# A change to a kernel

A Trainium2 kernel in Tile. Each change is traced through the code before it is run; then its result is given, and at the end why.

## The inputs

From the reference program:

~~~python
D_MODEL = 1024
BATCH = 1
SEQ = 256
DEPTH = 1
HEAD_DIM = 64
SB_HEADS = 8
MB_HEADS = 8
SB_WIDTH = SB_HEADS * HEAD_DIM
MB_WIDTH = MB_HEADS * HEAD_DIM
SB_QBLOCK = 128
MB_BLOCK = 256
MB_TOPK = 3
MB_QCHUNK = 64
REL_BUCKETS = 32
REL_MAX_DIST = 128
IN_WIDTH = 3 * SB_WIDTH + 3 * MB_WIDTH + 2 * D_MODEL
N_EXPERTS = 64
N_GROUPS = 8
TOPK_GROUPS = 4
TOPK_EXPERTS = 8
EXPERT_FF = 256
SHARED_FF = 256
ROUTED_SCALE = 2.5
MOE_ROW_BLOCK = 256
N_MOD = 6
EPS = 1e-6
NEG = -1e30
D_CONV = D_MODEL
CONV_WIDTH = 3
MLA_HEADS = 8
QK_NOPE = 128
QK_ROPE = 64
V_HEAD = 128
Q_LORA = 256
KV_LORA = 128
ROPE_THETA = 10000.0
Q_BLOCK = 128
MEM_LEN = 256
MEM_HEADS = 4
MEM_HEAD_DIM = D_MODEL // MEM_HEADS
N_EXPERTS_2 = 16
EXPERT_FF_2 = 1024
CAPACITY_FACTOR = 2
IN_COLS = 3 * D_CONV + Q_LORA + KV_LORA + QK_ROPE + 2 * D_MODEL
_drawn_inputs = setup_inputs
def setup_inputs(seed=0):
    out = dict(first_inputs(seed))
    for name, value in second_inputs(seed + 1).items():
        if name != "x":
            out[name + "_2"] = value
    return out
def setup_inputs(seed=0):
    import zlib
    import numpy as np
    out = dict(_drawn_inputs(seed))
    spreads = {}
    factors = {'norm_mix_g_2': 2.917,
     'conv_b_2': 4.249,
     'q_norm_g_2': 8.0,
     'kv_norm_g_2': 8.0,
     'b_gate_2': 8.0,
     'norm_mem_g_2': 8.0,
     'norm_memkv_g_2': 8.0,
     'norm_moe_g_2': 10.209,
     'norm_final_g_2': 8.031}
    for name, (base, spread) in spreads.items():
        noise = np.random.default_rng([zlib.crc32(name.encode()), seed]).standard_normal(out[name].shape)
        drawn = base * np.exp(spread * noise) if base else spread * noise
        out[name] = __import__('jax').numpy.asarray(drawn.astype(out[name].dtype))
    for name, factor in factors.items():
        out[name] = (out[name] * factor).astype(out[name].dtype)
    return out
~~~

## The kernel

This version passes the check below. Parts that the changes do not touch are left out, as marked.

~~~python
import math
from collections import deque
from contextlib import ExitStack, nullcontext
import numpy as np
import concourse.bass as bass
import concourse.tile as tile
from concourse import mybir
from concourse.masks import make_identity
F32 = mybir.dt.float32
F32R = mybir.dt.float32r
BF16 = mybir.dt.bfloat16
I32 = mybir.dt.int32
AF = mybir.ActivationFunctionType
ALU = mybir.AluOpType
AX = mybir.AxisListType.X
PSUM = bass.MemoryType.PSUM
DRAM = bass.MemoryType.DRAM
P = 128
T = 256
D = 1024
KD = D // P
# ... lines 22 to 38 stand in the diff
            out.append(g)
    return out
GROUP_PAIRS = _group_pairs()
TAP = None
def tap(nc, name, ap):
    if TAP is not None and name in TAP:
        nc.sync.dma_start(TAP[name], ap)
def body(tc, I, out):
    nc = tc.nc
    ctx = ExitStack()
    const = ctx.enter_context(tc.tile_pool(name="const", bufs=1))
    dram = ctx.enter_context(tc.tile_pool(name="dram", bufs=1, space=DRAM))
# ... lines 51 to 54 left out
    def bank(tag="d"):
        return banks["pool"].tile([P, 512], F32, name="ps_" + tag, tag=tag, bufs=banks["bufs"][tag])
    def big(slot, shape, dt, name):
        return const.tile(shape, dt, name=name, tag=f"m{slot}")
# ... lines 59 to 65 left out
    lanes = deque()
    def ring_tile():
        w = big(lanes[0], [P, 2048], F32, "w")
        lanes.rotate(-1)
        return w
    def add_lanes(*ids):
        lanes.extend(ids)
    def drop_lanes(*ids):
        for i in ids:
            lanes.remove(i)
    def load(src):
        w = ring_tile()
        w = w[:, :src.shape[-1]]
        nc.sync.dma_start(w, src)
        return w
    def cload(name, shape, dt=F32, eng=None):
        t = const.tile(shape, dt, name="c_" + name)
        (eng or nc.scalar).dma_start(t, I[name])
        return t
    vec = cload("vec", list(I["vec"].shape), eng=nc.sync)
    xT = big(0, [P, KD, T], F32, "xT")
    def col(name, n):
        o = VEC[name]
        return vec[:, o:o + n]
    ident = const.tile([P, P], F32, name="ident")
    make_identity(nc, ident)
# ... lines 92 to 96 left out
    nc.vector.tensor_add(ident2, ident[:, :64], ident[:, 64:])
    ident32 = const.tile([P, 32], F32, name="ident32")
    nc.vector.tensor_add(ident32, ident2[:, :32], ident2[:, 32:])
    iota = col("iota", P)
    iotac = col("iotac", 1)
    slotc = lambda n: col("iotac" if n == 1 else f"slot{n}", 1)
    own = lambda n: col(f"own{n}", 2 * n)
    before = const.tile([P, T], BF16, name="before")
    nc.gpsimd.memset(before, 1.0)
    nc.gpsimd.affine_select(out=before, in_=before, pattern=[[1, T]], base=0, channel_multiplier=-1,
                            compare_op=ALU.is_gt, fill=0.0)
    after = const.tile([64, 64], F32, name="after")
    nc.gpsimd.memset(after, 1.0)
    nc.gpsimd.affine_select(out=after, in_=after, pattern=[[-1, 64]], base=0, channel_multiplier=1,
                            compare_op=ALU.is_gt, fill=0.0)
# ... lines 112 to 114 left out
    def squares(pool, acc, src, ks, scale=None, eng=None):
        for k in ks:
            sq = acc if k == 0 else pool.tile([P, T], F32, name="sq", tag="t1", bufs=5)
            last = nc.scalar.activation(sq, src[:, k], AF.Square, scale=1.0 if scale is None else scale[:, k:k + 1])
            if k:
                (eng or nc.gpsimd).tensor_add(acc, acc, sq)
        return last
    def token_sums(acc):
        ps = bank("t")
# ... lines 124 to 126 left out
    def rsqrt_of(pool, ms, width, after=None):
# ... lines 128 to 138 left out
        nc.scalar.activation(y, y, AF.Exp, scale=-0.5)
# ... lines 140 to 146 left out
        ps = bank(tag)
# ... lines 148 to 151 left out
    def order(late, early):
        tc.add_manual_dep(late.ins, early.ins.name,
# ... lines 154 to 167 left out
    def split(src, hi, lo, eng=nc.vector):
# ... lines 169 to 195 left out
        def chunk(self, w, nk, ncols, eng=nc.vector):
# ... lines 197 to 226 left out
    mem_k = big(1, [P, KD, T], F32, "mem_k")
# ... lines 228 to 237 left out
    def ada(ps, u, first, last, pair):
        for half in range(2):
            w = load(I["w_ada"][2 * pair + half]).rearrange("p (k n) -> p k n", k=4)
            for j in range(4):
                mm = nc.tensor.matmul(ps[32 * j:32 * j + 32], scz[:, 4 * half + j, 31 - u:63 - u], w[:, j],
# ... lines 243 to 254 left out
    hm = big(2, [P, KD, T], F32, "hm")
# ... lines 256 to 270 left out
    rmc = const.tile([P, 2], F32, name="rmc")
# ... lines 272 to 296 left out
    for i in range(4):
        mm = ada(ps_a, i, i == 0, i == 3, i)
# ... lines 299 to 305 left out
    bias = big(11, [P, 8, 256], F32, "bias")
    for i in range(4):
        ps = bank("t")
# ... lines 309 to 323 left out
    caprow = const.tile([1, 64], F32, name="caprow")
    nc.gpsimd.dma_start(caprow, I["caprow"])
    qk = {}
    for nm, slot in (("sb", 3), ("mb", 4)):
# ... lines 328 to 375 left out
    def scores(lhs, rhs, n, i0, l0, nl, r0, nr, stop=True):
# ... lines 377 to 383 left out
    def softplus(ps, nq, name):
# ... lines 385 to 387 left out
        nc.scalar.activation(t, t, AF.Exp, scale=-1.0)
        nc.scalar.activation(t, t, AF.Ln, bias=1.0)
        sp = (keep() if nq == P else spl()).rearrange("p (h q) -> p h q", q=nq)
        nc.vector.scalar_tensor_tensor(sp.rearrange("p h q -> p (h q)"), f, 0.0, t, op0=ALU.max, op1=ALU.add)
        nc.gpsimd.affine_select(out=sp, in_=sp, pattern=[[0, 512 // nq], [1, nq]], base=0, channel_multiplier=-1,
                                compare_op=ALU.is_gt, fill=0.0)
        return sp
    def stick(ps, nq):
        a = (keep() if nq == P else aTs()).rearrange("p (h q) -> p h q", q=nq)
        nc.scalar.activation(a, ps, AF.Exp)
        nc.gpsimd.affine_select(out=a, in_=a, pattern=[[0, 512 // nq], [1, nq]], base=0, channel_multiplier=-1,
                                compare_op=ALU.is_gt, fill=0.0)
        return a
    def av(nm, v, j, a0, a1):
        ps = bank("t").rearrange("p (a t) -> p a t", a=2)
# ... lines 403 to 429 left out
    def mb_p(n, i0, qb):
        nk = P * (qb + 1)
        pss = scores(qk["q_mb"], qk["k_mb"], n, i0, qb * P, P, 0, nk)
        ps_ = []
        for r in range(2):
            s = pa.tile([P, n, nk], F32, name="mb_s", tag="t512", bufs=3)
            nc.vector.tensor_add(s, pss[r], bias[:, 2 * i0 + r:2 * (i0 + n - 1) + r + 1:2, T - nk:])
            m = pa.tile([P, n], F32, name="mb_m", tag="mbm", bufs=4)
            nc.vector.reduce_max(m, s, axis=AX)
            nc.vector.tensor_scalar(m, m, -1.0, 0.0, op0=ALU.mult, op1=ALU.add)
            l = pa.tile([P, n], F32, name="mb_l", tag="mbl", bufs=4)
            for i in range(n):
                nc.scalar.activation(s[:, i], s[:, i], AF.Exp, bias=m[:, i:i + 1], accum_out=l[:, i:i + 1])
            nc.vector.reciprocal(l, l)
            p = (keep() if nk == P else spl()).rearrange("p (h q) -> p h q", h=n)
            for i in range(n):
                nc.gpsimd.tensor_scalar(p[:, i], s[:, i], l[:, i:i + 1], 0.0, op0=ALU.mult, op1=ALU.add)
            ps_.append(p)
# ... lines 448 to 450 left out
    for j in range(2):
        p1 = mb_p(2, 2 * j, 1)
        a0 = []
        for r in range(2):
            ps = bank("t").rearrange("p (h q) -> p h q", h=2)
            for i in range(2):
                nc.tensor.transpose(ps[:, i, :P], p0[r][:, 2 * j + i], ident)
                nc.tensor.transpose(ps[:, i, P:], p1[r][:, i, :P], ident)
            a = aTs().rearrange("p (h q) -> p h q", h=2)
            nc.vector.tensor_copy(a, ps)
            a0.append(a)
        ps = bank("t").rearrange("p (h q) -> p h q", h=4)
        for r in range(2):
            for i in range(2):
                nc.tensor.transpose(ps[:, 2 * r + i], p1[r][:, i, P:], ident)
# ... lines 466 to 472 stand in the diff
        g_chunk(sg_sb[:, 2 * c:2 * c + 2], c, raw=True)
        more_ada()
    nc.scalar.activation(sg_sb, sg_sb, AF.Sigmoid)
    ada_cols(ps_a2, 4, 8)
    A2 = const.tile([P, KD], F32, name="A2")
    nc.vector.scalar_tensor_tensor(A2, mod[:, 4], 1.0, col("norm2_g", KD), op0=ALU.add, op1=ALU.mult)
    B2 = mod[:, 3]
    ps = bank("t")
# ... lines 481 to 494 left out
    for c in range(2):
        gts = []
        for u in range(2):
            gts.append(gmb().rearrange("p (a t) -> p a t", a=2))
# ... lines 499 to 505 left out
    b2row = big(6, [P, D], F32, "b2row")
    for q in range(2):
        ps = bank("t")
        for k in range(4):
            nc.tensor.matmul(ps[:, k * P:(k + 1) * P], B2[:, 4 * q + k:4 * q + k + 1].to_broadcast([P, P]), ident,
                             start=True, stop=True)
        nc.vector.tensor_copy(b2row[:, q * 512:(q + 1) * 512], ps)
    hx = big(7, [P, KD, T + 1], F32, "hx")
    nc.vector.tensor_copy(hx[:, :, T], B2)
    h2 = hx[:, :, :T]
    acc = pa.tile([P, T], F32, name="acc", tag="acc", bufs=2)
    ps_lg = bank("s")
    for c in range(4):
        def ev_x(j, ps):
            for a in range(2):
                k = 2 * c + a
                nc.vector.scalar_tensor_tensor(xT[:, k], ps[:, a], mod[:, 2, k:k + 1], xT[:, k],
                                               op0=ALU.mult, op1=ALU.add)
        SP.feat(I["w_out"][c], m_hi, m_lo, 256, KD, ev_x)
        squares(pa, acc, xT, (2 * c, 2 * c + 1), eng=nc.vector if c == 3 else nc.gpsimd)
        for k in (2 * c, 2 * c + 1):
            r = 64 * (k % 2)
            nc.tensor.matmul(ps_lg[r:r + 64, :T], wra[:, k], xT[:, k], start=(k < 2), stop=(k >= KD - 2),
# ... lines 529 to 538 stand in the diff
    lgT = pa.tile([P, T], F32, name="lgT")
    nc.vector.tensor_copy(lgT, ps_lg[:, :T])
    ps = bank("t").rearrange("p (b e) -> p b e", b=2)
    score = const.tile([P, 2, 64], F32, name="score")
    for b in range(2):
        nc.tensor.matmul(ps[:, b, :64], lgT[:, b * P:(b + 1) * P], ident2, start=True, stop=True)
        nc.vector.scalar_tensor_tensor(score[:, b], ps[:, b, :64], r2[:, b:b + 1], b0, op0=ALU.mult, op1=ALU.add)
    r2row = rows(const.tile([P, T], F32, name="r2row"), r2)
    b1.close()
    b2 = ExitStack()
    open_banks(b2, "b2", d=1, t=2, g=1, u=1, y=2, c=1)
# ... lines 550 to 562 stand in the diff
    for b in range(2):
        for q in range(2):
            s = slice(q * 512, (q + 1) * 512)
            t = pe.tile([P, 512], F32, name="htt", tag="yy")
            nc.scalar.activation(t, raws[2 * b + q], AF.Copy, scale=r2c[:, b:b + 1])
# ... lines 568 to 589 left out
    nc.vector.tensor_scalar(gn, gm, 1.0, -NEG, op0=ALU.subtract, op1=ALU.mult)
# ... lines 591 to 603 left out
    nc.vector.tensor_copy(selb, sel)
    cc = pm.tile([64, 1], F32, name="cc")
    ps = bank("t").rearrange("p (u e) -> p u e", u=2)
    for b in range(2):
# ... lines 608 to 616 stand in the diff
    nc.vector.tensor_scalar(same, crow, cc, 0.0, op0=ALU.is_equal, op1=ALU.add)
    nc.vector.tensor_mul(same, same, after)
    nc.vector.tensor_add(gtr, gtr, same)
    pos = pm.tile([64, 1], F32, name="pos")
    nc.vector.reduce_sum(pos, gtr, axis=AX)
    perm = pm.tile([64, 64], F32, name="perm")
    nc.vector.tensor_scalar(perm, iota[:64, :64], pos, 0.0, op0=ALU.is_equal, op1=ALU.add)
    permb = pm.tile([64, 64], BF16, name="permb")
    nc.vector.tensor_copy(permb, perm)
    ec = pm.tile([64, 2, 32], F32, name="ec")
    nc.vector.tensor_copy(ec[:, 0], iotac[:64].to_broadcast([64, 32]))
    nc.vector.tensor_copy(ec[:, 1], cc.to_broadcast([64, 32]))
    ps = bank("t").rearrange("p (u n) -> p u n", u=2)
    for u in range(2):
        idx_pe = nc.tensor.matmul(ps[:32, u, :64], ec[:, u], perm, start=True, stop=True)
# ... lines 632 to 637 left out
    ws = pm.tile([P, 2], F32, name="ws")
    nc.vector.reduce_sum(ws, wt, axis=AX)
    nc.vector.reciprocal(ws, ws)
    for b in range(2):
        nc.vector.tensor_scalar(wt[:, b], wt[:, b], ws[:, b:b + 1], 2.5, op0=ALU.mult, op1=ALU.mult)
    ps = bank("t")
    nc.tensor.matmul(ps[:64, :T], selb[:, 0], before, start=True, stop=False)
    nc.tensor.matmul(ps[:64, P:T], selb[:, 1], before[:, :P], start=False, stop=True)
    ps2 = bank("t").rearrange("p (u t) -> p u t", u=2)
# ... lines 647 to 652 stand in the diff
    rkT = pm.tile([64, T], F32, name="rkT")
    nc.vector.scalar_tensor_tensor(rkT, ps[:64, :T], 1.0, selT, op0=ALU.add, op1=ALU.mult)
    nc.vector.tensor_scalar(rkT, rkT, 1.0, 0.0, op0=ALU.subtract, op1=ALU.add)
    rkTb = pm.tile([64, T], BF16, name="rkTb")
    nc.vector.tensor_copy(rkTb, rkT)
    over = pm.tile([1, 64], F32, name="over")
    nc.vector.tensor_tensor(over, cso, caprow, op=ALU.is_gt)
    flag = pm.tile([1, 1], F32, name="flag")
    nc.vector.reduce_max(flag, over, axis=AX)
    flagi = pm.tile([1, 1], I32, name="flagi")
    nc.vector.tensor_copy(flagi, flag)
# ... lines 664 to 732 stand in the diff
        src = tensor[bass.ds(reg, 1)] if half is None else tensor[bass.ds(reg, 1), half]
        issued.append(nc.sync.dma_start(w, src.rearrange("e p n -> p (e n)")).ins)
# ... lines 735 to 741 stand in the diff
            cap = P // n
            for b in range(2):
                g_dve[:] = [nc.vector.tensor_tensor(
                    G[:, b, g].rearrange("p (e s) -> p e s", e=n),
                    iota[:, None, :cap].to_broadcast([P, n, cap]),
                    rkS[:, b, i0:i0 + n, None].to_broadcast([P, n, cap]), op=ALU.is_equal)]
        return G
    def expert_pair(groups, G):
        xg = big(xgs[0], [P, KD, 2 * P], F32, "xg")
        xgs.rotate(1)
# ... lines 752 to 759 left out
            nc.scalar.copy(xg[:, 2 * q:2 * q + 2], ps)
        for g, (i0, n) in enumerate(groups):
            expert_group(i0, n, G[:, :, g], xg[:, :, g * P:(g + 1) * P])
    def expert_group(i0, n, G, xg):
# ... lines 764 to 770 stand in the diff
        ps = bank("t")
        for j in range(n):
            c = permb[:, i0 + j:i0 + j + 1]
            nc.tensor.matmul(ps[cap * j:cap * (j + 1), :T],
# ... lines 775 to 777 left out
        nc.vector.tensor_scalar(S, ps[:, :T], slotc(n), 0.0, op0=ALU.is_equal, op1=ALU.add)
        ps = bank("t")
        for b in range(2):
            nc.tensor.matmul(ps[:, :2 * n], G[:, b], wS[:, b, i0:i0 + n].rearrange("p e u -> p (e u)"),
                             start=(b == 0), stop=(b == 1))
        wsl = pe.tile([P, 1], F32, name="wsl", tag="wsl")
        if n > 1:
            wm = pe.tile([P, 2 * n], F32, name="wm", tag="wm")
            nc.vector.tensor_mul(wm, ps[:, :2 * n], own(n))
            nc.vector.reduce_sum(wsl, wm, axis=AX)
        else:
# ... lines 789 to 803 stand in the diff
        nc.vector.scalar_tensor_tensor(act, pg[:, 256:], wsl, sl, op0=ALU.mult, op1=ALU.mult)
        pt = bank("t")
        for f in range(2):
# ... lines 807 to 813 stand in the diff
        for h in range(2):
            py = bank("y")
            for f in range(2):
                for j in range(n):
                    nc.tensor.matmul(py[cap * j:cap * (j + 1)], aT[:, f, cap * j:cap * (j + 1)],
                                     wd[j][:, f, h * 512:(h + 1) * 512], start=(f == 0), stop=(f == 1), **tp(j))
            split(py, yh[:, h * 512:(h + 1) * 512], yl[:, h * 512:(h + 1) * 512])
        for q in range(KD // 2):
# ... lines 822 to 826 left out
            if i0 == GROUP_PAIRS[0][0][0]:
                nc.vector.tensor_copy(y1[:, 2 * q:2 * q + 2], ps)
            else:
                nc.vector.tensor_add(y1[:, 2 * q:2 * q + 2], ps, y1[:, 2 * q:2 * q + 2])
    G = slots(GROUP_PAIRS[0])
# ... lines 832 to 859 stand in the diff
        h2 = big(xgs[0], [P, KD, T], F32, "h2")
        for k in range(KD):
            nc.vector.scalar_tensor_tensor(h2[:, k], xT[:, k], A2[:, k:k + 1], r2row, op0=ALU.mult, op1=ALU.mult)
            nc.scalar.activation(h2[:, k], h2[:, k], AF.Identity, bias=B2[:, k:k + 1])
        with tc.For_i(0, 64, 1) as e:
            wc = pe.tile([P, 2], F32, name="wc", tag="wsl2")
            nc.sync.dma_start(wc, wov_d[bass.ds(e, 1)].rearrange("e (b p) -> p (e b)", p=P))
            ws = [eload(I["w_gu"], e, half).rearrange("p (k n) -> p k n", k=4) for half in range(2)]
            wd = eload(I["w_down_e"], e, None).rearrange("p (f n) -> p f n", f=2)
            aT = pe.tile([P, 2, T], F32, name="aTf", tag="yy")
            for b in range(2):
                pg = bank("u")
                for k in range(KD):
                    nc.tensor.matmul(pg, h2[:, k, b * P:(b + 1) * P], ws[k // 4][:, k % 4],
                                     start=(k == 0), stop=(k == KD - 1))
                sl = pe.tile([P, 256], F32, name="slf", tag="sl")
                nc.scalar.activation(sl, pg[:, :256], AF.Silu)
                act = pe.tile([P, 256], F32, name="actf", tag="act")
                nc.vector.scalar_tensor_tensor(act, pg[:, 256:], wc[:, b:b + 1], sl, op0=ALU.mult, op1=ALU.mult)
                pt = bank("t").rearrange("p (f s) -> p f s", f=2)
                for f in range(2):
                    nc.tensor.transpose(pt[:, f, :P], act[:, f * P:(f + 1) * P], ident)
                nc.vector.tensor_copy(aT[:, :, b * P:(b + 1) * P], pt[:, :, :P])
            for q in range(KD // 2):
                ps = bank("c").rearrange("p (a t) -> p a t", a=2)
                for a in range(2):
                    k = 2 * q + a
                    for f in range(2):
                        nc.tensor.matmul(ps[:, a], wd[:, f, k * P:(k + 1) * P], aT[:, f], start=(f == 0),
                                         stop=(f == 1))
                nc.vector.tensor_add(y1[:, 2 * q:2 * q + 2], ps, y1[:, 2 * q:2 * q + 2])
    del issued[:]
    for gp in GROUP_PAIRS[FB:]:
        expert_pair(gp, slots(gp))
    tap(nc, "y1", y1)
# ... lines 895 to 901 stand in the diff
    nc.gpsimd.dma_start(cos2, I["cos"])
    sin2 = pb.tile([P, T], F32, name="sin2")
    nc.gpsimd.dma_start(sin2, I["sin"])
    fg = col("final_g", KD)
    fgm = pb.tile([P, KD], F32, name="fgm")
    nc.vector.tensor_mul(fgm, fg, col("norm_mix_g", KD))
    h_hi = big(8, [P, KD, T], F32R, "h_hi")
    h_lo = big(9, [P, KD, T], F32R, "h_lo")
    def scaled_split(k, g):
        nc.scalar.activation(h_hi[:, k], xT[:, k], AF.Copy, scale=g[:, k:k + 1])
        nc.vector.scalar_tensor_tensor(h_lo[:, k], xT[:, k], g[:, k:k + 1], h_hi.bitcast(F32)[:, k],
                                       op0=ALU.mult, op1=ALU.subtract)
    for k in range(KD):
        nc.vector.scalar_tensor_tensor(xT[:, k], y1[:, k], mod[:, 5, k:k + 1], xT[:, k], op0=ALU.mult, op1=ALU.add)
        scaled_split(k, fgm)
    acc, acc2 = [pb.tile([P, T], F32, name="acc", tag="acc", bufs=2) for _ in range(2)]
    squares(pb, acc, xT, range(KD))
    last = squares(pb, acc2, xT, range(KD), scale=fg, eng=nc.vector)
    r1 = rsqrt_of(pb, token_sums(acc), D, last)
    m2 = pb.tile([P, 2], F32, name="m2")
    nc.vector.tensor_mul(m2, r1, r1)
    nc.vector.tensor_mul(m2, m2, token_sums(acc2))
    r12 = rsqrt_of(pb, m2, D)
# ... lines 925 to 953 left out
    def conv():
        for c in range(4):
# ... lines 956 to 959 left out
            def ev_v(j, ps):
# ... lines 961 to 963 left out
                for a in range(2):
                    k = 2 * c + a
                    cw = lambda u: col("conv_w", 24)[:, 8 * u + k:8 * u + k + 1]
                    y = yc[:, a]
                    nc.scalar.activation(y, vp[:, a, 1:T + 1], AF.Identity, scale=cw(1),
                                         bias=col("conv_b", KD)[:, k:k + 1])
                    nc.vector.scalar_tensor_tensor(y, vp[:, a, 0:T], cw(0), y, op0=ALU.mult, op1=ALU.add)
                    nc.vector.scalar_tensor_tensor(y, vp[:, a, 2:T + 2], cw(2), y, op0=ALU.mult, op1=ALU.add)
# ... lines 972 to 977 left out
            yield
            SP.feat(I["w_in2"][8 + c], h_hi, h_lo, 256, KD, ev_v)
            yield
            SP.feat(I["w_in2"][4 + c], h_hi, h_lo, 256, KD, ev_gb)
            yield
    cv = conv()
    for _ in range(2):
        next(cv)
    def low_norm(src, g, nk, width, into):
        r = rstd_of(pb, src, nk, width)
        for k in range(nk):
            hk = pb.tile([P, T], F32, name="hk", tag="t1", bufs=5)
            nc.vector.scalar_tensor_tensor(hk, src[:, k], g[:, k:k + 1], r, op0=ALU.mult, op1=ALU.mult)
# ... lines 991 to 993 left out
    cq_hi, cq_lo = low_norm(cq, col("q_norm_g", 2), 2, 256, (low[:, 0:2], low[:, 2:4]))
    ck_hi, ck_lo = low_norm(ckv, col("kv_norm_g", 1), 1, 128, (low[:, 4:5], low[:, 5:6]))
    next(cv)
# ... lines 997 to 999 left out
    v_ml = big(13, [P, 2, D], F32, "v_ml")
# ... lines 1001 to 1003 left out
    wk = load(I["w_ukv"])
# ... lines 1005 to 1010 left out
    def softmax(pool, ps, scale):
        m = pool.tile([P, 2], F32, name="sm_m", tag="smm", bufs=4)
        nc.vector.reduce_max(m, ps, axis=AX)
        nc.vector.tensor_scalar(m, m, -scale, 0.0, op0=ALU.mult, op1=ALU.add)
        l = pool.tile([P, 2], F32, name="sm_l", tag="sml", bufs=4)
        p = tsm().rearrange("p (b n) -> p b n", b=2)
        for b in range(2):
            nc.scalar.activation(p[:, b], ps[:, b], AF.Exp, bias=m[:, b:b + 1], scale=scale,
                                 accum_out=l[:, b:b + 1])
        nc.vector.reciprocal(l, l)
        for b in range(2):
            nc.gpsimd.tensor_scalar(p[:, b], p[:, b], l[:, b:b + 1], 0.0, op0=ALU.mult, op1=ALU.add)
        return p
    def flipped(p):
        pt = bank("t").rearrange("p (c q) -> p c q", c=2)
        for c in range(2):
            for b in range(2):
                nc.tensor.transpose(pt[:, c, b * P:(b + 1) * P], p[:, b, c * P:(c + 1) * P], ident)
# ... lines 1029 to 1031 left out
    for h in range(8):
        ps = bank("s").rearrange("p (b n) -> p b n", b=2)
# ... lines 1034 to 1038 left out
        next(cv, None)
# ... lines 1040 to 1044 left out
    for _ in cv:
        pass
    r1r = rows(pb.tile([P, T], F32, name="r1r"), r1)
    for k in range(KD):
        nc.vector.scalar_tensor_tensor(xT[:, k], xT[:, k], fg[:, k:k + 1], r1r, op0=ALU.mult, op1=ALU.mult)
    tap(nc, "xmid", xT)
# ... lines 1051 to 1056 stand in the diff
        def ev_sg(dst, c0):
            def f(j, ps):
                nc.vector.tensor_mul(dst, ps, rb)
                for a in range(2):
                    nc.scalar.activation(dst[:, a], dst[:, a], AF.Sigmoid,
                                         bias=col("b_gate", 16)[:, c0 + a:c0 + a + 1])
# ... lines 1063 to 1073 left out
    add_lanes(7, 20)
# ... lines 1075 to 1077 left out
    for c in range(4):
        def ev(j, ps):
            nc.vector.tensor_add(xT[:, 2 * c:2 * c + 2], ps, xT[:, 2 * c:2 * c + 2])
            for k in (2 * c, 2 * c + 1):
                scaled_split(k, col("norm_mem_g", KD))
# ... lines 1083 to 1085 left out
    add_lanes(11, 12)
    rm = rsqrt_of(pb, token_sums(acc), D, last)
# ... lines 1088 to 1091 left out
    def mem_scores(h):
        ps = bank("s").rearrange("p (b n) -> p b n", b=2)
        for b in range(2):
            for u in range(2):
                nc.tensor.matmul(ps[:, b], qm[:, 2 * h + u, b * P:(b + 1) * P], mem_k[:, 2 * h + u],
                                 start=(u == 0), stop=(u == 1))
        return softmax(pb, ps, 1.0 / 16.0)
    def mem_out(h, p):
        a = flipped(p)
        po = bank("t").rearrange("p (u q) -> p u q", u=2)
        for u in range(2):
            for c in range(2):
                nc.tensor.matmul(po[:, u], mem_v[:, c, (2 * h + u) * P:(2 * h + u + 1) * P], a[:, c],
# ... lines 1105 to 1123 left out
    for c in range(4):
# ... lines 1125 to 1127 left out
        squares(pb, acc, xT, (2 * c, 2 * c + 1), eng=nc.vector if c == 3 else nc.gpsimd)
        for k in (2 * c, 2 * c + 1):
            nc.scalar.activation(h3[:, k], xT[:, k], AF.Copy, scale=col("norm_moe_g", KD)[:, k:k + 1])
# ... lines 1131 to 1135 left out
    nc.vector.tensor_copy(r3, rsqrt_of(pb, token_sums(acc), D))
# ... lines 1137 to 1140 left out
    ps = bank("t").rearrange("p (b e) -> p b e", b=2)
# ... lines 1142 to 1148 left out
    pm = b4.enter_context(tc.tile_pool(name="pm2", bufs=1))
# ... lines 1150 to 1152 left out
    nc.vector.reduce_max(mx, lg2, axis=AX)
# ... lines 1154 to 1161 left out
    ps = bank("t")
# ... lines 1163 to 1185 left out
    ps = bank("t").rearrange("p (b e) -> p b e", b=2)
# ... lines 1187 to 1190 left out
    G = big(15, [P, 2, E2, C2E], F32R, "G2")
# ... lines 1192 to 1198 left out
    ps = bank("t").rearrange("p (q n) -> p q n", q=4)
# ... lines 1200 to 1207 left out
    nc.vector.reduce_sum(wqs, wq, axis=AX)
    ps = bank("t").rearrange("p (e q) -> p e q", e=4)
# ... lines 1210 to 1229 left out
        ps = bank("g")
# ... lines 1231 to 1237 left out
        ps = bank("t")
# ... lines 1239 to 1259 left out
        py = bank("y")
# ... lines 1261 to 1284 left out
    r = rstd_of(pm, xT, KD, D, table=True, fast=True)
    of = big(10, [P, KD, T], F32, "of")
    for k in range(KD):
        nc.vector.scalar_tensor_tensor(of[:, k], xT[:, k], col("norm_final_g", KD)[:, k:k + 1], r,
                                       op0=ALU.mult, op1=ALU.mult)
# ... lines 1290 to 1297 left out
def _chunks(w, nk, ncols, pmajor):
    n = w.shape[1]
    w = w.reshape(P, nk, n) if pmajor else w.reshape(nk, P, n).transpose(1, 0, 2)
    return np.ascontiguousarray(
        w.reshape(P, nk, n // ncols, ncols).transpose(2, 0, 1, 3).reshape(n // ncols, P, nk * ncols))
def _t5_tables():
    dist = 255 - np.arange(384)
    n = np.maximum(dist, 0)
    nf = np.maximum(n, 1).astype(np.float32)
    large = 16 + (np.log(nf / np.float32(16)) / np.float32(math.log(8.0)) * np.float32(16)).astype(np.int32)
    b = np.where(n < 16, n, np.minimum(large, 31))
    oneh = (b[None, :] == np.arange(32)[:, None]) & (dist >= 0)[None, :]
    mask = np.where(dist >= 0, 0.0, NEG).astype(np.float32)
    return oneh.astype(np.float32), np.ascontiguousarray(np.broadcast_to(mask, (8, 384)))
def _rope_tables():
    inv = 1.0 / (np.float32(10000.0) ** (np.arange(0, 64, 2, dtype=np.float32) / np.float32(64)))
    ang = inv.astype(np.float32)[:, None] * np.arange(T, dtype=np.float32)[None]
    c, s = np.cos(ang), np.sin(ang)
    return (np.ascontiguousarray(np.concatenate([c, c, c, c]).astype(np.float32)),
            np.ascontiguousarray(np.concatenate([-s, s, -s, s]).astype(np.float32)))
def layout(inp):
    g = {k: np.asarray(v) for k, v in inp.items()}
    o = {}
    o["xT"] = np.ascontiguousarray(g["x"][0].T).reshape(P, KD, T)
    cols = []
    def addv(name, a):
        VEC[name] = sum(c.shape[1] for c in cols)
        cols.append(a)
    addv("c", g["c"][0].reshape(P, KD))
    addv("b_ada", g["b_ada"][0].reshape(6, P, KD).transpose(1, 0, 2).reshape(P, 48))
    for nm in ("norm1_g", "norm2_g"):
        addv(nm, g[nm][0].reshape(P, KD))
    addv("final_g", g["final_g"].reshape(P, KD))
    for nm in ("norm_mix_g", "norm_mem_g", "norm_memkv_g", "norm_moe_g"):
        addv(nm, g[nm + "_2"][0].reshape(P, KD))
    addv("norm_final_g", g["norm_final_g_2"].reshape(P, KD))
    addv("q_norm_g", g["q_norm_g_2"][0].reshape(2, P).T)
    addv("kv_norm_g", g["kv_norm_g_2"][0].reshape(1, P).T)
    addv("conv_w", g["conv_w_2"][0].reshape(24, P).T)
    addv("conv_b", g["conv_b_2"][0].reshape(KD, P).T)
    addv("b_gate", g["b_gate_2"][0].reshape(16, P).T)
    o["memT"] = np.ascontiguousarray(g["mem_2"][0].T).reshape(P, KD, T)
    w2 = g["w_in_2"][0]
    w2 = np.concatenate([w2[:, :3520], w2[:, 3456:3520], w2[:, 3520:]], axis=1)
# ... lines 1342 to 1349 left out
    o["w_ukv"] = np.ascontiguousarray(ukv.transpose(0, 2, 1, 3)).reshape(P, 2048)
    o["cos"], o["sin"] = _rope_tables()
    o["w_mem_q"] = _chunks(g["w_mem_q_2"][0], KD, 256, True)
    o["w_mem_kv"] = _chunks(g["w_mem_kv_2"][0], KD, 256, True)
    o["w_mem_out"] = _chunks(_perm_out(g["w_mem_out_2"][0]), KD, 256, False)
    o["w_router2"] = np.ascontiguousarray(g["w_router_2"][0].reshape(P, KD, 16))
    gu = np.stack([g["w_exp_gate_2"][0].reshape(16, P, KD, 4, 256), g["w_exp_up_2"][0].reshape(16, P, KD, 4, 256)],
                  axis=4)
    o["w_gu2"] = np.ascontiguousarray(gu.transpose(0, 2, 1, 3, 4, 5)).reshape(16, KD, P, 2048)
    o["w_down2"] = np.ascontiguousarray(
        _perm_out(g["w_exp_down_2"][0]).reshape(16, 4, 2, P, D).transpose(0, 1, 3, 2, 4)).reshape(16, 4, P, 2 * D)
    pidx = np.arange(P)
    addv("iotac", pidx[:, None].astype(np.float32))
    for n in (2, 4):
        cap = P // n
# ... lines 1365 to 1372 stand in the diff
    o["w_gu"] = np.ascontiguousarray(
        gu.reshape(N_EXP, P, 2, 4, 512).transpose(0, 2, 1, 3, 4)).reshape(N_EXP, 2, P, 2048)
    o["w_down_e"] = np.ascontiguousarray(
        _perm_out(g["w_down_e"][0]).reshape(N_EXP, 2, P, D).transpose(0, 2, 1, 3)).reshape(N_EXP, P, 2 * D)
# ... lines 1377 to 1382 stand in the diff
    o["w_ada"] = np.ascontiguousarray(wa).reshape(24, P, 2048)
    o["w_in"] = _chunks(g["w_in"][0], KD, 256, True)
    o["w_branch_sb"] = _chunks(g["w_branch_sb"][0], 4, 512, False)
    o["w_branch_mb"] = _chunks(g["w_branch_mb"][0], 4, 512, False)
    o["w_out"] = _chunks(_perm_out(g["w_out"][0]), KD, 256, False)
    oneh, dmask = _t5_tables()
    o["t5"] = np.zeros((32, 776), np.float32)
# ... lines 1390 to 1393 left out
def kernel(**inputs):
    import concourse.bacc as bacc
    from concourse.bass_utils import run_bass_kernel_spmd
    nc = bacc.Bacc("TRN2", target_bir_lowering=False, num_devices=1)
    arrays = {k: np.ascontiguousarray(v) for k, v in layout(inputs).items()}
# ... lines 1399 to 1405 left out
    return np.ascontiguousarray(y.reshape(D, T).T)[None]
~~~

## The check

Each version is built for the chip and then run in the instruction-level simulator with its race detector on. The run must end, and the outputs must be finite and agree with the reference within bounds. A version can fail by a data race, a semaphore race, a deadlock, NaN or inf, wrong values, a read of memory that it has not written, or a refusal by the build. The simulator fills memory that was never written with NaN and refuses most reads of bytes that still belong to an earlier tile. Tile gives a tile its slot at its first write; tiles of one tag take their slots in the order in which the code first writes them, while other ready work may be reordered; a deadlock over slots is found when the kernel is built.

## Change 1, to the kernel above

~~~diff
--- before.py
+++ after.py
@@ -22,17 +22,18 @@
 EPS = 1e-6
 NEG = -1e30
 FB = 9
+FILL = {1: (1,), 2: (1,), 4: (1,)}
 N_EXP = 64
-N1, N2 = 4, 36
+NF, N1, N2 = 2, 4, 34
 CAP1, CAP2, CAP4 = 128, 64, 32
 def _group_pairs():
-    s = [(i, 1) for i in range(N1)]
-    p = [(N1 + 2 * i, 2) for i in range(N2 // 2)]
-    q = [(N1 + N2 + 4 * i, 4) for i in range((N_EXP - N1 - N2) // 4)]
+    s = [(NF + i, 1) for i in range(N1)]
+    p = [(0, NF)] + [(NF + N1 + 2 * i, 2) for i in range(N2 // 2)]
+    q = [(NF + N1 + N2 + 4 * i, 4) for i in range((N_EXP - NF - N1 - N2) // 4)]
     out = []
     while s or p or q:
         g = []
-        for lst in (p, p) if len(out) < 4 or (len(p) > 2 and len(out) % 2) or not q else (q, s if s else p):
+        for lst in (p, p) if len(out) < 4 or not q or (len(out) % 2 and len(p) - 2 >= len(q) - len(s)) else (q, s or p):
             if lst:
                 g.append(lst.pop(0))
         if g:
@@ -466,7 +467,9 @@
         a1 = aTs().rearrange("p (h q) -> p h q", h=4)
         nc.vector.tensor_copy(a1, ps)
         av("mb", v_mb, j, a0, [a1[:, 2 * r:2 * r + 2] for r in range(2)])
-    add_lanes(10, 12, 13)
+    mem_kd = dram.tile([P, KD, T], F32, name="mem_kd")
+    nc.sync.dma_start(mem_kd, mem_k)
+    add_lanes(10, 12, 13, 1)
     gmb = quarters(11, "gmb")
     sg_sb = big(7, [P, KD, T], F32, "sg_sb")
     for c in range(4):
@@ -529,10 +532,21 @@
                              tile_position=(0, r))
             nc.scalar.activation(h2[:, k], xT[:, k], AF.Copy, scale=A2[:, k:k + 1])
     tap(nc, "x1", xT)
-    drop_lanes(10, 12, 13)
-    wv = [big(10 + c, [P, 2048], F32, "wv") for c in range(4)]
-    for c in range(4):
-        nc.sync.dma_start(wv[c], I["w_mem_kv"][4 + c])
+    drop_lanes(10)
+    wide = deque((10, 11, 16))
+    extra = deque([I["w_mem_kv"][4 + c] for c in range(4)] + [I["w_up_sh"], I["w_down_sh"]])
+    parked = deque()
+    def park(eng=nc.gpsimd):
+        if extra:
+            w = big(wide[0], [P, 2048], F32, "wx")
+            wide.rotate(-1)
+            eng.dma_start(w, extra.popleft())
+            parked.append(w)
+    for _ in range(2):
+        park(nc.sync)
+    shg = load(I["w_gate_sh"])
+    fixed = [load(I["w_gu"][e, u]) for u in range(2) for e in range(NF)] + [load(I["w_down_e"][e]) for e in range(NF)]
+    park(nc.sync)
     r2 = rsqrt_of(pa, token_sums(acc), D, sig_last[0])
     r2c = const.tile([P, 2], F32, name="r2c")
     nc.gpsimd.tensor_copy(r2c, r2)
@@ -550,13 +564,78 @@
     pm = b2.enter_context(tc.tile_pool(name="pm", bufs=1))
     pe = b2.enter_context(tc.tile_pool(name="pe", bufs=2))
     y1 = big(6, [P, KD, T], F32, "y1")
+    sgl = pm.tile([P, 2, T], F32, name="sgl")
+    sgb = pm.tile([P, 2, 2], F32, name="sgb")
+    def shared(ps, w, a):
+        w = w.rearrange("p (k n) -> p k n", k=KD)
+        for k in range(KD):
+            nc.tensor.matmul(ps[:, :T + 1], w[:, k, a * P:(a + 1) * P], hx[:, k], start=(k == 0), stop=(k == KD - 1))
+            yield
+    def shared_act(u, a, ps):
+        b = sgb[:, u, a:a + 1]
+        nc.vector.tensor_copy(b, ps[:, T:T + 1])
+        t = pe.tile([P, T], F32, name="sgt", tag="act")
+        nc.vector.tensor_mul(t, ps[:, :T], r2row)
+        if u == 0:
+            nc.scalar.activation(sgl[:, a], t, AF.Silu, bias=b)
+        else:
+            nc.vector.scalar_tensor_tensor(sgl[:, a], t, b, sgl[:, a], op0=ALU.add, op1=ALU.mult)
+    mem_v = None
+    def values():
+        nonlocal mem_v
+        mem_v = big(5, [P, 2, D], F32, "mem_v")
+        for c in range(4):
+            w = parked.popleft().rearrange("p (k n) -> p k n", k=KD)
+            for b in range(2):
+                ps = bank("d")
+                for k in range(KD):
+                    nc.tensor.matmul(ps[:, :256], hm[:, k, b * P:(b + 1) * P], w[:, k], start=(k == 0),
+                                     stop=(k == KD - 1))
+                    if k < KD - 1:
+                        yield
+                nc.scalar.activation(mem_v[:, b, 256 * c:256 * c + 256], ps[:, :256], AF.Copy, scale=rmc[:, b:b + 1])
+                if b == 0:
+                    yield
+            yield park
+    def shared_down():
+        w = parked.popleft().rearrange("p (f n) -> p f n", f=2)
+        for j in range(4):
+            ps = bank("d").rearrange("p (a t) -> p a t", a=2)
+            for a in range(2):
+                o = (2 * j + a) * P
+                for f in range(2):
+                    nc.tensor.matmul(ps[:, a], w[:, f, o:o + P], sgl[:, f], start=(f == 0), stop=(f == 1))
+                    yield
+            nc.vector.tensor_add(y1[:, 2 * j:2 * j + 2], ps, y1[:, 2 * j:2 * j + 2])
+    def pieces():
+        for a in range(2):
+            yield from shared(gate[a], shg, a)
+        yield from values()
+        add_lanes(2, 10)
+        w = parked.popleft()
+        for a in range(2):
+            ps = bank("d")
+            yield from shared(ps, w, a)
+            shared_act(1, a, ps)
+        add_lanes(11, 7)
+        yield from shared_down()
+        add_lanes(16)
+    gate = [bank("y") for _ in range(2)]
+    todo = pieces()
+    def fill(after, n=1):
+        for _ in range(n):
+            with tc.issue_after(after.ins):
+                then = next(todo, None)
+            if then:
+                then()
     raws = []
     for b in range(2):
         for q in range(2):
             ps = bank("cdug"[2 * b + q])
             for k in range(4):
-                nc.tensor.transpose(ps[:, k * P:(k + 1) * P], h2[:, 4 * q + k, b * P:(b + 1) * P], ident)
+                raw_pe = nc.tensor.transpose(ps[:, k * P:(k + 1) * P], h2[:, 4 * q + k, b * P:(b + 1) * P], ident)
             raws.append(ps)
+    fill(raw_pe, 5)
     score_act = nc.scalar.activation(score, score, AF.Sigmoid)
     ht_hi = big(8, [P, 2, D], F32R, "ht_hi")
     ht_lo = big(9, [P, 2, D], F32R, "ht_lo")
@@ -608,9 +687,10 @@
         nc.tensor.matmul(ps[:64, 0, :64], onesb[:, :64], selb[:, b], start=(b == 0), stop=(b == 1))
     for b in range(2):
         count_pe = nc.tensor.matmul(ps[:64, 1, :1], selb[:, b], onesb[:, :1], start=(b == 0), stop=(b == 1))
-    nc.vector.tensor_copy(cc, ps[:64, 1, :1])
+    fill(count_pe, 5)
+    nc.vector.tensor_add(cc, ps[:64, 1, :1], col("first_c", 1)[:64])
     crow = pm.tile([64, 64], F32, name="crow")
-    nc.vector.tensor_copy(crow, ps[:64, 0, :64])
+    nc.vector.tensor_add(crow, ps[:64, 0, :64], col("first_r", 64)[:64])
     gtr = pm.tile([64, 64], F32, name="gtr")
     nc.vector.tensor_scalar(gtr, crow, cc, 0.0, op0=ALU.is_gt, op1=ALU.add)
     same = pm.tile([64, 64], F32, name="same")
@@ -647,6 +727,7 @@
     for b in range(2):
         nc.tensor.transpose(ps2[:64, 0, b * P:(b + 1) * P], sel[:, b], ident)
         rank_pe = nc.tensor.transpose(ps2[:64, 1, b * P:(b + 1) * P], wt[:, b], ident)
+    fill(rank_pe, 4)
     sw = pm.tile([64, 2, T], F32, name="sw")
     nc.vector.tensor_copy(sw, ps2[:64])
     selT, wT = sw[:, 0], sw[:, 1]
@@ -664,69 +745,24 @@
     ps = bank("t").rearrange("p (u b n) -> p u b n", u=2, b=2)
     for b in range(2):
         nc.tensor.matmul(ps[:, 0, b, :64], rkT[:, b * P:(b + 1) * P], perm, start=True, stop=True)
-        nc.tensor.matmul(ps[:, 1, b, :64], wT[:, b * P:(b + 1) * P], perm, start=True, stop=True)
+        last_pe = nc.tensor.matmul(ps[:, 1, b, :64], wT[:, b * P:(b + 1) * P], perm, start=True, stop=True)
+    fill(last_pe, 6)
     rkS = pm.tile([P, 2, 64], F32, name="rkS")
     nc.vector.tensor_copy(rkS, ps[:, 0, :, :64])
     wS = pm.tile([P, 2, 64, 2], F32R, name="wS")
     nc.scalar.copy(wS[:, :, :, 0], ps[:, 1, :, :64])
     nc.vector.tensor_sub(wS[:, :, :, 1], ps[:, 1, :, :64], wS.bitcast(F32)[:, :, :, 0])
     capc = pm.tile([64, 1], F32, name="capc")
-    lt = pm.tile([64, 2], F32, name="lt")
-    nc.vector.tensor_scalar(lt[:, 0:1], pos, float(N1), float(CAP1 - CAP2), op0=ALU.is_lt, op1=ALU.mult)
-    nc.vector.tensor_scalar(lt[:, 1:2], pos, float(N1 + N2), float(CAP2 - CAP4), op0=ALU.is_lt, op1=ALU.mult)
-    nc.vector.tensor_add(capc, lt[:, 0:1], lt[:, 1:2])
+    lt = pm.tile([64, 3], F32, name="lt")
+    nc.vector.tensor_scalar(lt[:, 0:1], pos, float(NF + N1), float(CAP1 - CAP2), op0=ALU.is_lt, op1=ALU.mult)
+    nc.vector.tensor_scalar(lt[:, 1:2], pos, float(NF + N1 + N2), float(CAP2 - CAP4), op0=ALU.is_lt, op1=ALU.mult)
+    nc.vector.tensor_scalar(lt[:, 2:3], pos, float(NF), float(CAP2 - CAP1), op0=ALU.is_lt, op1=ALU.mult)
+    nc.vector.reduce_sum(capc, lt, axis=AX)
     nc.vector.tensor_scalar(capc, capc, float(CAP4), 0.0, op0=ALU.add, op1=ALU.add)
     wov = pm.tile([64, T], F32, name="wov")
     nc.vector.scalar_tensor_tensor(wov, rkT, capc, wT, op0=ALU.is_ge, op1=ALU.mult)
     wov_d = dram.tile([64, T], F32, name="wov_d")
     nc.gpsimd.dma_start(wov_d, wov)
-    sgl = pm.tile([P, 2, T], F32, name="sgl")
-    sgb = pm.tile([P, 2, 2], F32, name="sgb")
-    def shared(ps, u, a):
-        w = shw[u].rearrange("p (k n) -> p k n", k=KD)
-        for k in range(KD):
-            nc.tensor.matmul(ps[:, :T + 1], w[:, k, a * P:(a + 1) * P], hx[:, k], start=(k == 0), stop=(k == KD - 1))
-            yield
-    def shared_act(u, a, ps):
-        b = sgb[:, u, a:a + 1]
-        nc.vector.tensor_copy(b, ps[:, T:T + 1])
-        t = pe.tile([P, T], F32, name="sgt", tag="act")
-        nc.vector.tensor_mul(t, ps[:, :T], r2row)
-        if u == 0:
-            nc.scalar.activation(sgl[:, a], t, AF.Silu, bias=b)
-        else:
-            nc.vector.scalar_tensor_tensor(sgl[:, a], t, b, sgl[:, a], op0=ALU.add, op1=ALU.mult)
-    shw = [load(I["w_gate_sh"])]
-    gate = [bank("y") for _ in range(2)]
-    list(shared(gate[0], 0, 0))
-    with tc.issue_after(rank_pe.ins):
-        list(shared(gate[1], 0, 1))
-    mem_v = None
-    def values():
-        nonlocal mem_v
-        mem_v = big(5, [P, 2, D], F32, "mem_v")
-        for c in range(4):
-            w = wv[c].rearrange("p (k n) -> p k n", k=KD)
-            for b in range(2):
-                ps = bank("d")
-                for k in range(KD):
-                    nc.tensor.matmul(ps[:, :256], hm[:, k, b * P:(b + 1) * P], w[:, k], start=(k == 0),
-                                     stop=(k == KD - 1))
-                    if k < KD - 1:
-                        yield
-                nc.scalar.activation(mem_v[:, b, 256 * c:256 * c + 256], ps[:, :256], AF.Copy, scale=rmc[:, b:b + 1])
-                yield
-    def shared_down():
-        w = shw[2].rearrange("p (f n) -> p f n", f=2)
-        for j in range(4):
-            ps = bank("d").rearrange("p (a t) -> p a t", a=2)
-            for a in range(2):
-                o = (2 * j + a) * P
-                for f in range(2):
-                    nc.tensor.matmul(ps[:, a], w[:, f, o:o + P], sgl[:, f], start=(f == 0), stop=(f == 1))
-                    yield
-            nc.vector.tensor_add(y1[:, 2 * j:2 * j + 2], ps, y1[:, 2 * j:2 * j + 2])
-    add_lanes(16)
     xgs, yys = deque((3, 4)), deque((14, 15))
     def eload(tensor, reg, half):
         w = ring_tile()
@@ -735,7 +771,6 @@
         return w
     issued = []
     g_dve = []
-    todo = iter(())
     def slots(groups):
         G = pe.tile([P, 2, 2, P], F32R, name="G", tag="G")
         for g, (i0, n) in enumerate(groups):
@@ -764,7 +799,7 @@
         cap = P // n
         tp = lambda j: dict(tile_position=(0, cap * j)) if n > 1 else {}
         regs, first = [], []
-        for j in range(n):
+        for j in range(n if i0 else 0):
             with tc.issue_after(issued[-8]) if len(issued) >= 8 else nullcontext():
                 regs.append(nc.sync.value_load(idx[0:1, i0 + j:i0 + j + 1], min_val=0, max_val=63))
             first.append(eload(I["w_gu"], regs[j], 0))
@@ -789,15 +824,17 @@
             nc.vector.reduce_sum(wsl, ps[:, :2], axis=AX)
         pg = bank("u")
         for half in range(2):
-            ws = [w.rearrange("p (k n) -> p k n", k=4)
-                  for w in (first if half == 0 else [eload(I["w_gu"], r, 1) for r in regs])]
+            if i0 == 0:
+                ws = fixed[NF * half:NF * half + NF]
+            else:
+                ws = first if half == 0 else [eload(I["w_gu"], r, 1) for r in regs]
+            ws = [w.rearrange("p (k n) -> p k n", k=4) for w in ws]
             for k in range(4):
                 for j in range(n):
                     mm = nc.tensor.matmul(pg[cap * j:cap * (j + 1)], xg[:, 4 * half + k, cap * j:cap * (j + 1)],
                                      ws[j][:, k], start=(half == 0 and k == 0), stop=(half == 1 and k == 3),
                                      **tp(j))
-                with tc.issue_after(mm.ins):
-                    next(todo, None)
+                fill(mm, FILL[n][k % len(FILL[n])])
         sl = pe.tile([P, 256], F32, name="sl", tag="sl")
         nc.scalar.activation(sl, pg[:, :256], AF.Silu)
         act = pe.tile([P, 256], F32, name="act", tag="act")
@@ -807,7 +844,8 @@
             nc.tensor.transpose(pt[:, f * P:(f + 1) * P], act[:, f * P:(f + 1) * P], ident)
         aT = pe.tile([P, 2, P], F32, name="aT2", tag="aT2")
         nc.scalar.copy(aT.rearrange("p f s -> p (f s)"), pt[:, :256])
-        wd = [eload(I["w_down_e"], r, None).rearrange("p (f n) -> p f n", f=2) for r in regs]
+        wd = fixed[2 * NF:] if i0 == 0 else [eload(I["w_down_e"], r, None) for r in regs]
+        wd = [w.rearrange("p (f n) -> p f n", f=2) for w in wd]
         yy = big(yys[0], [P, 2, D], F32R, "yy")
         yys.rotate(1)
         yh, yl = yy[:, 0], yy[:, 1]
@@ -832,28 +870,14 @@
     with tc.issue_after(g_dve[0].ins):
         for a in range(2):
             shared_act(0, a, gate[a])
-    free = {2: (12,), 3: (13, 2), 4: (10,), 5: (11,)}
-    def pieces():
-        yield from values()
-        for a in range(2):
-            ps = bank("d")
-            yield from shared(ps, 1, a)
-            shared_act(1, a, ps)
-        yield from shared_down()
-    todo = pieces()
-    add_lanes(4, 15)
+    lanes.extendleft((15, 4))
     for i, gp in enumerate(GROUP_PAIRS[:FB]):
         expert_pair(gp, G)
         if i == 0:
             drop_lanes(4, 15)
-        if i < 2:
-            shw.append(big(10 + i, [P, 2048], F32, "shw"))
-            nc.sync.dma_start(shw[-1], I[("w_up_sh", "w_down_sh")[i]])
-        add_lanes(*free.get(i, ()))
         if i + 1 < FB:
             G = slots(GROUP_PAIRS[i + 1])
-    for _ in todo:
-        pass
+    print('left', len(list(todo)))
     todo = iter(())
     fl = nc.values_load(flagi[0:1, 0:1], min_val=0, max_val=1)
     with tc.If(fl > 0):
@@ -895,7 +919,7 @@
     b2.close()
     b3 = ExitStack()
     open_banks(b3, "b3", d=2, s=3, t=3)
-    drop_lanes(2, 10, 11, 12, 13, 20)
+    drop_lanes(1, 2, 7, 10, 11, 12, 13, 20)
     SP = Split(3, 4, 14)
     pb = b3.enter_context(tc.tile_pool(name="pb", bufs=1))
     cos2 = pb.tile([P, T], F32, name="cos2")
@@ -1051,6 +1075,8 @@
     m_hi = big(11, [P, KD, T], F32R, "m_hi")
     m_lo = big(12, [P, KD, T], F32R, "m_lo")
     add_lanes(13)
+    mem_k = big(1, [P, KD, T], F32, "mem_k")
+    nc.sync.dma_start(mem_k, mem_kd)
     for c in range(4):
         s = slice(2 * c, 2 * c + 2)
         gc_, gm_ = [t512().rearrange("p (a t) -> p a t", a=2) for _ in range(2)]
@@ -1365,8 +1391,10 @@
         addv(f"slot{n}", (pidx % cap)[:, None].astype(np.float32))
         addv(f"own{n}", (pidx[:, None] // cap == np.arange(2 * n)[None] // 2).astype(np.float32))
     addv("iota", np.broadcast_to(np.arange(P, dtype=np.float32), (P, P)))
-    caps = np.where(np.arange(64) < N1, CAP1, np.where(np.arange(64) < N1 + N2, CAP2, CAP4))
-    o["caprow"] = caps.astype(np.float32)[None]
+    e = np.arange(64)
+    first = np.where(e < NF, 1000 * (NF - e), 0).astype(np.float32)
+    caps = np.where(e < NF, CAP2, np.where(e < NF + N1, CAP1, np.where(e < NF + N1 + N2, CAP2, CAP4)))
+    o["caprow"] = (first + caps).astype(np.float32)[None]
     o["w_router"] = g["w_router"][0].reshape(P, KD, N_EXP)
     o["router_bias"] = g["router_bias"]
     gu = np.concatenate([g["w_gate_e"][0], g["w_up_e"][0]], axis=-1)
@@ -1377,6 +1405,10 @@
     o["w_gate_sh"] = _chunks(g["w_gate_sh"][0], KD, 256, True)[0]
     o["w_up_sh"] = _chunks(g["w_up_sh"][0], KD, 256, True)[0]
     o["w_down_sh"] = _chunks(_perm_out(g["w_down_sh"][0]), 2, D, False)[0]
+    e = np.arange(P)
+    first = np.where(e < NF, 1000 * (NF - e), 0).astype(np.float32)
+    addv("first_c", first[:, None])
+    addv("first_r", np.broadcast_to(first[:64], (P, 64)))
     o["vec"] = np.ascontiguousarray(np.concatenate(cols, axis=1))
     wa = g["w_ada"][0].reshape(D, 6, P, KD).swapaxes(-1, -2).reshape(D, 6 * D)
     wa = wa.reshape(P, 2, 4, 12, 512).transpose(3, 1, 0, 2, 4)
~~~

### Trace

1. The hunks in order.
- Constants: `FILL`, `NF=2`, `N2=34`, a new pairing rule in `_group_pairs`.
- `mem_k` is stored to the DRAM tile `mem_kd`, and slot 1 joins the ring.
- `wv` is replaced by `wide` slots 10, 11, 16 with `extra`, `parked` and `park`. `shg` and six `fixed` tiles go into the ring.
- Shared-expert helpers move up. `pieces` now starts with the gate. `fill` is called at four router points. The gate takes two "y" banks and values take "d".
- `first_c` and `first_r` are added to the counts. `capc` gains a third term.
- `expert_group` uses `fixed` when `i0 == 0`, and `fill` replaces `next(todo)`.
- Lanes 15 and 4 go to the front of the ring. The `free` table disappears.
- The later drop list gains 1 and 7, and `mem_k` is reloaded. Layout changes `caprow` and adds two `vec` columns groups.

2. Does the grouping cover all experts? s has 4 items (positions 2 to 5). p has (0,2) plus 17 pairs, positions 6 to 39. q has (64-40)/4 = 6 items, positions 40 to 63. Pairs 0 to 3 take 8 of p, leaving 10. Pair 4: q and s. Pair 5: 10-2 >= 5-3, so p,p. Pair 6: q,s. Pair 7: 6 >= 4-2, p,p. Pair 8: q,s, leaving q=3, s=1. Pair 9: p,p (4 left). Pair 10: q, s, leaving q=2. Pair 11: 2 >= 2, p,p. Pair 12: q,p. Pair 13: -1 >= 1 is false, so q,p. Everything is consumed in 14 pairs, and `FB=9` is inside that.

3. Do positions 0 and 1 really hold experts 0 and 1? `first` is 2000, 1000, 0, and a count is at most 256. `cc` and `crow` both carry it, so comparisons agree and pos is 0, 1. `first_c` is built for 128 rows and sliced `[:64]`; `first_r` is 64 wide. Both are added before `o["vec"]` is concatenated. Each add reads one PSUM tensor and one SBUF tensor on VectorE, which the Trainium skill (PSUM) permits.

4. `ec[:,1]` now carries the offset into `cso`. `caprow` at position 0 is 2000+64 and at 1 is 1000+64, so the flag tests count > 64. These are small integers, exact in fp32. The `capc` sum: pos 0: 64+32-64+32 = 64. Pos 3: 64+32+32 = 128. Pos 10: 32+32 = 64. Pos 50: 32. They match `caps`, and also P/n of each group. An overflow goes to the `tc.If` path with the same thresholds.

5. Are the parked weights popped in the right order? `park` three times: chunks 0, 1, 2 in slots 10, 11, 16. After chunk 0, `yield park` puts chunk 3 in 10. After chunk 1, `w_up_sh` goes in 11. After chunk 2, `w_down_sh` goes in 16. After chunk 3, `extra` is empty and nothing happens. Pops: four chunks, then up, then down. `add_lanes(2, 10)` follows the last read of `hm` and of chunk 3; `add_lanes(11, 7)` follows the last `hx` matmul; `add_lanes(16)` follows the down matmuls. No slot is in both lists with a live reader still to be traced.

6. Could a `park` be lost in `list(todo)`, which does not call what it yields? Yields: gate 16, values 4 x 16 = 64, up 16, down 16, total 112. Fills: 5+5+4+6 = 20, then 8 per group over 18 groups = 144. 164 exceeds 112, so the generator ends about group index 11 and the last park comes at yield 80. Nothing is left.

7. Gate: 16 of the first 20 yields complete both y banks before `shared_act(0, a, gate[a])`. Fills 17 to 20 open a "d" group with k=0..3, which continues in expert 0. Printed users of banks there are t, u, y and c; raws[1] held "d" but its printed reader, the `htt` loop, precedes fill 17. Any bank tags in lines 568 to 603 and 752 to 759 are not printed. Does a y allocation fall between? The first printed one is `py`, after the gate is read.

8. Is `y1` written before `shared_down` adds to it? The generator reaches down after 96 yields, which is group index 9. The first group, `i0 == 0`, copies into `y1`; `GROUP_PAIRS[0][0][0]` is 0. `sgl[:, a]` is written by `shared_act(0)` before `shared_act(1)`. Closed by those two tests.

9. Ring: `shg` plus six `fixed` need seven lanes without a wrap, since the fixed tiles are held until expert group 0. Lanes 12, 13, 1 are there after `drop_lanes(10)`. The initial lanes are in lines left out; the later drop list names 20, and slots 17 to 19 appear nowhere else in print, which suggests four or more. With seven lanes there is no wrap. With fewer, a fixed load would wait on a tile used later. The printed lines do not show the number.

10. Pair 0 by hand. `extendleft((15, 4))` gives 4, 15 first. Group (0,2): `range(n if i0 else 0)` loads nothing; `fixed[0:2]` is half 0 of experts 0, 1, `fixed[2:4]` half 1, `fixed[4:]` down. This matches the comprehension, u outer and e inner. yy is slot 14. Group (6,2): half 0 goes in 4 and 15, half 1 in `shg`'s lane and the next, down in the following two. Those carried tiles already read by the gate matmuls or by group 0. Pair 1's xg takes slot 4, after its reader, and 4 and 15 are dropped. A later n=4 group needs four lanes for half 0, and half 1 is loaded after half 0's matmuls are written, so reuse runs forward.

11. `mem_k`: the store to `mem_kd` precedes the first ring write of slot 1, both tracked by Tile. Lane 1 is dropped at the start of b3, and `mem_scores` looks up `mem_k` after the reload. The DMA page warns that a read after a DMA write needs its semaphore; Tile places that wait on the DRAM tile, as on `wov_d`. Lane 7 is dropped before `add_lanes(7, 20)`, so no duplicate appears.

12. Slot 16 is now written before b1 closes. Its earlier owner is unprinted; if its last read came later in the code, the DMA would wait on it. No printed line reads slot 16 beyond that point. Space: `vec` grows by 65 columns, 260 bytes, `lt` by 4; the total cannot be formed.

13. Forecast: no printed line leads to a failure. The riskiest new access is the fixed weights held across the router; it is closed by `range(n if i0 else 0)` and the front insertion of 4 and 15, subject to the ring length. Next is the reload of `mem_k`, closed by the drop of lane 1. The remaining risk is a slot deadlock from an unprinted lane count or slot 16 owner. A pass is expected.

Verdict before the run: it passes the check (chance of passing: 80 in 100).

### Result

The version passed the check.

## Why change 1 passed

A near version deadlocked:

~~~text
DeadlockException: Deadlock detected!
Tile wx_4446 (needed by I-4447, InstDMACopy from kernel.py::543) is waiting for a slot of tag 'm16' of pool 'const' (bufs=1); all of that tag's slots are held by wx_2746.
Tile G_4614 (needed by I-4615, InstTensorTensor from kernel.py::776) is waiting for a slot of tag 'G' (without tag= or offset=, a tile's tag is its name) of pool 'pe' (bufs=2); all of that tag's slots are held by G_4046, G_4342.
Tile w_4178 (needed by I-4179, InstDMACopy from kernel.py::767) is waiting for a slot of tag 'm2' of pool 'const' (bufs=1); all of that tag's slots are held by hm_97.
[cut]
~~~

From that version to this one:

~~~diff
--- before.py
+++ after.py
@@ -23,5 +23,5 @@
 NEG = -1e30
 FB = 9
-FILL = {1: (0,), 2: (1, 0), 4: (1,)}
+FILL = {1: (1,), 2: (1,), 4: (1,)}
 N_EXP = 64
 NF, N1, N2 = 2, 4, 34
@@ -612,4 +612,5 @@
             yield from shared(gate[a], shg, a)
         yield from values()
+        add_lanes(2, 10)
         w = parked.popleft()
         for a in range(2):
@@ -617,5 +618,7 @@
             yield from shared(ps, w, a)
             shared_act(1, a, ps)
+        add_lanes(11, 7)
         yield from shared_down()
+        add_lanes(16)
     gate = [bank("y") for _ in range(2)]
     todo = pieces()
@@ -868,5 +871,4 @@
         for a in range(2):
             shared_act(0, a, gate[a])
-    free = {3: (2, 10), 4: (11, 7), 5: (16,)}
     lanes.extendleft((15, 4))
     for i, gp in enumerate(GROUP_PAIRS[:FB]):
@@ -874,5 +876,4 @@
         if i == 0:
             drop_lanes(4, 15)
-        add_lanes(*free.get(i, ()))
         if i + 1 < FB:
             G = slots(GROUP_PAIRS[i + 1])
~~~

The version could most easily have broken where a slot joins the ring. Slot 2 holds `hm`, which `values()` reads until its last matmul, just before yield 80 (gate 16, values 64). `add_lanes(2, 10)` stands after `yield from values()`, so no ring tile can ask for slot 2 before all of `hm`'s readers are written.

The near version took the time from the pair index: `free = {3: (2, 10), ...}`. Its `FILL` gave a pair of n=2 groups only 4 + 4 steps, so after pair 3 the count was 20 + 8·4 = 52, in the middle of chunk 2. The message shows `w_4178` waiting for m2, "held by hm_97". Likely the matmuls of that weight stand ahead of the remaining `hm` readers on TensorE. `wx_4446`, by count `w_down_sh` parked at yield 64, then waits behind `wx_2746`, likely chunk 2. G_4614 is likely a consequence.

The rule comes from the message and the code: a slot is freed only after all its tile's readers, so with bufs=1 a request must not precede readers that depend on it. With the new `FILL` alone, pair 3 ends at 84, past 80, and the old table would also fit (not run).

On a chip. No chip run of this version is shown, and a pass in the simulator leaves that open.

The trace in hindsight. Step 5 decided it: "`add_lanes(2, 10)` follows the last read of `hm` and of chunk 3". It is true, and it names the guard that the near version lacked. Recounted: 14 pairs in step 2, capacities 64, 128, 64, 32 in step 4, 112 yields against 20 + 144 = 164 in step 6, and 65 columns, 260 bytes, in step 12.

Step 13 ranked the fixed weights as riskiest, while the near run failed on the lanes. Steps 9 and 10 rested on an unprinted lane count (seven assumed), step 12 on an unprinted owner of slot 16, and step 7 on unprinted bank uses. The pass settles all of these for the build and simulator, without showing the lane count.

To carry over. When interleaved work frees slots for a weight ring, count its steps up to the last reader of each slot and compare with where the slot joins the ring. Joining inside the generator, after that reader, does not depend on the fill rate.
